# A change to a kernel

A Trainium2 kernel in raw Bass. Each change is traced through the code before it is run; then its result is given, and at the end why.

## The inputs

From the reference program:

~~~python
D_MODEL = 2048
BATCH = 1
SEQ = 512
DEPTH = 1
DEC_BATCH = 8
DEC_SEQ = 4
PAST_LEN = 2048
PAGE_SIZE = 128
MIX_WIDTH = D_MODEL
MLA_WIDTH = MIX_WIDTH // 2
CMLP_WIDTH = MIX_WIDTH - MLA_WIDTH
V_HEAD = 128
MLA_HEADS = MLA_WIDTH // V_HEAD
QK_NOPE = 128
QK_ROPE = 64
Q_RANK = 512
KV_RANK = 256
CHUNK = 128
CMLP_GW = 128
CMLP_GROUPS = CMLP_WIDTH // CMLP_GW
D_IN = Q_RANK + KV_RANK + QK_ROPE + 2 * CMLP_WIDTH
MEM_LEN = 256
MEM_HEADS = 4
MEM_HD = 128
MEM_INNER = MEM_HEADS * MEM_HD
D_FF = 4 * D_MODEL
Q_BLOCK = 128
ROPE_THETA = 10000.0
EPS = 1e-6
MLA_SCALE = (QK_NOPE + QK_ROPE) ** -0.5
kernel_name = 'hymba_mla_chunkmlp_decoder_step'
~~~

The reference program's inputs, by name, type and shape:

~~~text
x_prompt: float32 [1, 512, 2048]
x_sample: float32 [8, 4, 2048]
cache_kv_latent: float32 [1, 160, 128, 256]
cache_k_rope: float32 [1, 160, 128, 64]
cache_mem_k: float32 [1, 8, 256, 4, 128]
cache_mem_v: float32 [1, 8, 256, 4, 128]
page_table: int32 [8, 16]
mem_prompt: float32 [1, 256, 2048]
norm_mix_g: float32 [1, 2048]
w_in: float32 [1, 2048, 2880]
q_norm_g: float32 [1, 512]
w_q_up: float32 [1, 512, 1536]
kv_norm_g: float32 [1, 256]
w_uk: float32 [1, 256, 8, 128]
w_uv: float32 [1, 256, 8, 128]
v_norm_g: float32 [1, 1024]
w_spatial: float32 [1, 8, 128, 128]
b_spatial: float32 [1, 8, 128]
attn_out_g: float32 [1, 1024]
cmlp_out_g: float32 [1, 1024]
w_out: float32 [1, 2048, 2048]
norm_mem_g: float32 [1, 2048]
mem_in_g: float32 [1, 2048]
w_mem_q: float32 [1, 2048, 512]
w_mem_k: float32 [1, 2048, 512]
w_mem_v: float32 [1, 2048, 512]
w_mem_o: float32 [1, 512, 2048]
norm_ffn_g: float32 [1, 2048]
w_ffn_up: float32 [1, 2048, 8192]
w_ffn_down: float32 [1, 8192, 2048]
final_norm_g: float32 [2048]
~~~

## The kernel

This version passes the check below. Parts that the changes do not touch are left out, as marked.

~~~python
from contextlib import ExitStack
import concourse.bass as bass
from concourse import mybir
F32 = mybir.dt.float32
F32R = mybir.dt.float32r
I32 = mybir.dt.int32
ALU = mybir.AluOpType
ACT = mybir.ActivationFunctionType
AX = mybir.AxisListType.X
P = 128
D = 2048
KD = D // P
NP, NB, TS = 512, 8, 4
NS = NB * TS
TOK = NP + NS
HALF = TOK // 2
HEADS, ROPE, RT = 8, 64, 2
PAST, PAGE = 2048, 128
PAGES = PAST // PAGE
QUART = PAGES // 4
# ... lines 21 to 29 left out
Z_Q, Z_KV, Z_PE, Z_V, Z_U, Z_TILES = 0, 4, 6, 7, 15, 23
# ... lines 31 to 73 left out
C_ID, C_ONE, C_COS, C_SIN = 0, 128, 256, 256 + TOK
C_CAUSAL = C_SIN + TOK
C_TRIL = C_CAUSAL + 128
C_BLOCK = C_TRIL + 128
C_NEW = C_BLOCK + NS
C_STACK = C_NEW + NB * NS
C_GROUP = C_STACK + 128
N_CONST = C_GROUP + 4
class Chain:
    def __init__(self, eng, sem):
        self.eng, self.sem, self.n, self.loop = eng, sem, 0, None
    def __call__(self, ins):
        ins.then_inc(self.sem, 1)
        self.n += 1
        self.eng.wait_ge(self.sem, self.n if self.loop is None else self.loop + self.n)
# ... lines 89 to 94 left out
def trunk(nc, w_stream, x_t, mem_t, gains, consts, w_sp_t, w_sp_4, b_sp, w_uk_t, w_uv_p, pool_t, pool_n,
          pages, mem_k_t, mem_v_p, y_t, kv_t, pe_t, mk_t, mv_p, cv_t, x_keep, h_keep, h_sums):
    with ExitStack() as ctx:
        ctx.enter_context(nc.sbuf_tensor("arena", [P, 53200], F32))
        ARENA = 16512
        at_end = [ARENA]
        def place(name, shape, dt, at):
            size = 4
            for s in shape[1:]:
                size *= s
            assert at % 32 == 0 and at + size <= 229344, (name, at, size)
            return nc.alloc_sbuf_tensor_at(name, shape, dt, offset=at)
# ... lines 107 to 117 left out
        C = fixed("consts_sb", [P, N_CONST])
        G = fixed("gains_sb", [P, N_GAINS])
        ACCA = place("head_square_sum", [P, TOK], F32, ARENA + 13312)
        S_AT = at_end[0]
        RX = fixed("rstd_x", [P, TOK])
        TMP_AT = at_end[0]
        TMP = [fixed(f"square{s}", [P, TOK]) for s in range(2)]
        ACC_AT = at_end[0]
        ACC = fixed("square_sum", [P, TOK])
        S = place("sample_probs", [P, 512], F32, S_AT)
# ... lines 128 to 131 left out
        KS = fixed("latent_sample", [P, RT, NS])
        PES = fixed("k_rope_sample", [P, NS])
# ... lines 134 to 139 left out
        HM, HN, HS, HR = HM2[:, 0:4], HN2[:, 0:4], HS2[:, 0:4], HR2[:, 0:4]
        QA = fixed("q_abs_batch", [P, RT, NS])
        QR = fixed("q_rope_batch", [P, NS])
        SNW = place("new_scores", [NS, NS], F32, S_AT + 2048)
        PNW = place("new_probs", [NS, NS], F32, S_AT + 2176)
        SMX = fixed("sample_part_max", [P, 2])
        SMQ = fixed("sample_quarter_max", [P, 1])
        SMB = fixed("sample_quarter_spread", [P, 4])
        SM = fixed("sample_max", [P, 1])
        SB = fixed("sample_bias", [P, 1])
        SS = fixed("sample_sum", [P, 2])
# ... lines 151 to 160 left out
        TB = at_end[0]
        T = TOK * 4
        XG = place("xg", [P, 2, KD, TOK], F32R, TB)
        Z = place("z", [P, Z_TILES, TOK], F32, TB + 32 * T)
        X = place("x", [P, KD, TOK], F32, TB + 32 * T)
        MR = place("mem_raw", [P, KD, MEM], F32, TB + 55 * T)
        WT = place("w_spatial_sb", [P, 8, 128], F32, TB + 136064)
        W4 = place("w_spatial4_sb", [NS, 8, NS], F32, TB + 140160)
        BS = place("b_spatial_sb", [P, 8, 128], F32, TB + 141184)
        MKO = place("mem_k_out", [P, MH, MEM], F32, TB + 67 * T)
        MVO = place("mem_v_out", [P, MB, 512], F32, TB + 149888)
        RB = place("rstd_b", [P, TOK], F32, TB + 71 * T)
# ... lines 173 to 179 stand in the diff
        KK = place("k_heads", [P, HEADS, NP], F32, TB + 63552)
        VV = place("v_heads", [P, 4, 1024], F32, TB + 79936)
        PR = place("probs", [P, 1280], F32, TB + 96320)
# ... lines 183 to 189 stand in the diff
        PTH = []
        off = 45056
        for kb, w in enumerate((512, 384, 256, 256)):
            PTH.append(place(f"probs_t{kb}", [P, 2, w], F32R, TB + off))
            off += 8 * w
        PST = place("sample_probs_t", [P, QUART, 4 * NS], F32, TB + 56320)
        SO = place("sample_latent_rows", [P, RT * 128], F32, ARENA + 12288)
        WUK = place("w_uk_sb", [P, HEADS, 256], F32, TB + 55 * T)
# ... lines 198 to 260 left out
        SQX = {o: place(f"out_squares{o}", [P, 2, TOK], F32, TB + at * T) for o, at in ((3, 55), (4, 57), (5, 59), (6, 62))}
        TERM_BANK = (4, 5, 6, 0, 1, 2, 3)
        SPREAD = (NS + TS) * NB
        QMK = place("mem_q_spread", [P, MH, SPREAD], F32, S_AT)
        PMK = [place("mem_probs_spread", [P, MH, SPREAD], F32, S_AT + 4608), QMK]
        MS = place("mem_sample_probs", [P, MEM], F32, TB + 133632)
        MOR = place("mem_sample_rows", [P, 128], F32, QAS_AT + 512)
# ... lines 268 to 276 stand in the diff
        ld_x = [sem(f"loaded_x{c}") for c in range(4)]
        ld_w = [sem(f"loaded_unit_slot{s}") for s in range(4)]
        ld_kt = [sem(f"loaded_page_cols{q}") for q in range(4)]
        ld_nat = sem("loaded_page_rows")
        w_hi, w_lo, w_used = sem("unit_hi"), sem("unit_lo"), sem("unit_used")
# ... lines 282 to 289 left out
        pj_hi, pj_lo = sem("proj_hi"), sem("proj_lo")
# ... lines 291 to 294 left out
        stg_q, stg_k, stg_v, sc, nb, ex, pn = [
            sem(n) for n in ("head_q_staged head_k_staged head_v_staged head_scored head_bias_ready head_exp "
                             "head_probs_ready").split()]
        qk_hi, v_hi = sem("head_qk_hi"), sem("head_v_hi")
        pt, pt_hi, pt_lo, pv, h_out = [sem(n) for n in "probs_t probs_t_hi probs_t_lo head_valued head_out".split()]
        qst, kt_used, s_loc, s_top, sn, s_bias, sex, s_t, pst, pvs, s_rows, s_cols, ol = [
# ... lines 301 to 341 left out
        def _(sp):
# ... lines 343 to 390 left out
            def store_hidden(j):
                sp.wait_ge(h_sq, j + 1)
                sp.dma_start(h_keep[:, bass.ds(j * 2, 2), :], HO[:, :, :]).then_inc(st_h, 16)
            def store_sums(j):
                sp.wait_ge(h_sum, j + 1)
                sp.dma_start(h_sums[:, bass.ds(j * 4, 4), :], HSB[:, :, :]).then_inc(st_s, 16)
# ... lines 397 to 494 left out
        def _(act):
# ... lines 496 to 499 left out
            act.dma_start(C[:, :], consts).then_inc(ld_c, 16)
# ... lines 501 to 505 left out
            def hi(n):
# ... lines 507 to 509 left out
                nc.scalar.copy(HL[n % 2][:, 0, :, :], RAW[:, n % 4, :, :]).then_inc(w_hi, 1)
            def hi_loop(i, k, first, per=4):
# ... lines 512 to 514 left out
                nc.scalar.copy(HL[n % 2][:, 0, :, :], RAW[:, n % 4, :, :]).then_inc(w_hi, 1)
            def square(name, k, src, w=TOK):
                if k == 0:
# ... lines 518 to 520 left out
                    nc.scalar.activation(ACC[:, 0:w], src, ACT.Square).then_inc(sq, 1)
# ... lines 522 to 526 left out
                nc.scalar.activation(TMP[k % 2][:, 0:w], src, ACT.Square).then_inc(sq, 1)
# ... lines 528 to 542 left out
            for k in range(KD):
                act.wait_ge(ld_x[k // 4], 16)
                nc.scalar.activation(XG[:, 0, k, :], X[:, k, :], ACT.Copy, scale=G[:, k:k + 1]).then_inc(xg_hi, 1)
# ... lines 546 to 565 left out
            def gelus(first, n):
                for k in range(first, first + n):
                    act.wait_ge(t_out, Z_V + k + 1)
                    nc.scalar.activation(Z[:, Z_V + k, :], Z[:, Z_V + k, :], ACT.Gelu_apprx_tanh).then_inc(gelu, 1)
            def squares(name, first, n, at):
                for k in range(first, first + n):
                    act.wait_ge(t_out, at + k + 1)
# ... lines 573 to 602 left out
            act.dma_start(kv_t, Z[:, Z_KV:Z_KV + RT, :]).then_inc(st_out, 16)
            act.dma_start(pe_t, Z[0:ROPE, Z_PE, :]).then_inc(st_out, 16)
            for n in range(42, 48):
                hi(n)
            for k in range(KD):
                act.wait_ge(m_scaled, 16)
                act.wait_ge(w_used, U_MEMK)
                nc.scalar.copy(MHL[:, 0, k, :], MR[:, k, :]).then_inc(m_hi, 1)
            hi(48)
            def proj_hi(dst, src, ready, value):
                act.wait_ge(ready, value)
                nc.scalar.copy(dst, src).then_inc(pj_hi, 1)
# ... lines 615 to 627 left out
            act.dma_start(cv_t, Z[:, Z_V:Z_V + 8, NP:TOK]).then_inc(st_out, 16)
# ... lines 629 to 646 left out
            act.dma_start(WUV[:, :, :], w_uv_p).then_inc(ld_uv, 16)
            hi(72)
            hi(73)
            act.wait_ge(c_n, 8)
            def head_exp(h):
# ... lines 652 to 658 stand in the diff
            def sample_exp(b):
                act.wait_ge(s_bias, b + 1)
                nc.scalar.activation(S[:, :], PSUM[:, 4, :], ACT.Exp, bias=SB[:, :], scale=MLA_SCALE,
                                     accum_out=SS[:, 0:1])
# ... lines 663 to 693 stand in the diff
            stage_hi(1, 0, 1)
            with act.Fori(0, HEADS // 2 - 1) as i:
                attend_turn(i, 0, 2)
                attend_turn(i, 1, 2)
            attend_turn(HEADS // 2 - 1, 0, 1)
            attend_turn(HEADS // 2 - 1, 1, 0)
            for k in range(8):
# ... lines 701 to 703 left out
                nc.scalar.copy(XG[:, 0, k, :], Z[:, Z_U + k, :]).then_inc(a_hi, 1)
# ... lines 705 to 708 left out
            for k in range(8):
                act.wait_ge(a_n, k + 1)
                nc.scalar.copy(XG[:, 0, 8 + k, :], Q[:, k, :]).then_inc(a_hi, 1)
# ... lines 712 to 721 left out
            def split_hi(name, first):
                for k in range(KD):
                    act.wait_ge(w_used, first)
# ... lines 725 to 729 left out
            nc.scalar.copy(KMH[:, 0, :, :], KMR[:, :, :]).then_inc(kmh, 1)
            hi(106)
            nc.scalar.copy(VMH[:, 0, :, :], VMR[:, :, :]).then_inc(kmh, 1)
# ... lines 733 to 736 left out
            def mem_q_hi(h):
# ... lines 738 to 740 left out
                nc.scalar.copy(QMH[h % 2][:, 0, :], QM[:, h, 0:NP]).then_inc(qmh, 1)
# ... lines 742 to 756 left out
            def prompt_probs_hi(h):
                for mb in range(MB):
                    act.wait_ge(mpt, 2 * h + mb + 1)
                    nc.scalar.copy(PTM[:, 0, mb, :], PSUM[:, 4 + mb, :]).then_inc(mpth, 1)
# ... lines 761 to 776 left out
            for k in range(MH):
                act.wait_ge(mo, k + 1)
                nc.scalar.copy(OMH[:, 0, k, 0:NP], QM[:, k, 0:NP]).then_inc(oh, 1)
            act.wait_ge(ms_q, 1)
            nc.scalar.copy(OMH[:, 0, :, NP:TOK], QM[:, :, NP:TOK]).then_inc(oh, 1)
            def x3_square(k):
# ... lines 783 to 786 left out
                nc.scalar.activation(dst[:, :], X[:, k, :], ACT.Square).then_inc(x3_sq, 1)
# ... lines 788 to 817 left out
            def x_last_hi(i):
                act.wait_ge(z_sum, i + 1)
                nc.scalar.copy(x_term(i, 4, 0), x_last_raw(i)).then_inc(z_hi, 1)
            def up_blocks_hi(j, r):
                act.wait_ge(ld_u[r % 4], (j + (r // 4 + 1)) * 16)
                act.wait_ge(w_used, j * 4 + (U_SEVEN + r - 1))
                nc.scalar.copy(HLA[r % 2][:, 0, :, :], UW[:, r % 4, 2:8, :]).then_inc(u_hi, 1)
            def up_sums_hi(j, r):
                s = r % 2
                act.wait_ge(u_sum, j * 4 + (r + 1))
                nc.scalar.copy(HLU[s][:, 0, :, :], UW[:, 4 + s, :, :]).then_inc(w_hi, 1)
            def hidden_square(j):
                act.wait_ge(u_relu, j * 2 + 2)
                nc.scalar.activation(HO[:, :, :], HO[:, :, :], ACT.Square).then_inc(h_sq, 1)
# ... lines 832 to 866 left out
            def up_copy(j, n):
                bank, dst, free = ((0, 0, 5), (2, 2, 7), (3, 3, 6), (4, 4, 7))[n]
# ... lines 869 to 909 left out
            def out_square(k, o):
# ... lines 911 to 917 left out
                nc.scalar.activation(dst[:, :, :], XO[o][:, :, :], ACT.Square).then_inc(o_sq, 1)
# ... lines 919 to 944 left out
        def _(dve):
            step = Chain(dve, vch)
            tt, ts, stt = nc.vector.tensor_tensor, nc.vector.tensor_scalar, nc.vector.scalar_tensor_tensor
# ... lines 948 to 951 left out
            dve.sem_inc(pt_lo, 1)
# ... lines 953 to 955 left out
            dve.sem_inc(ol, 1)
            dve.sem_inc(h_out, 1)
            dve.wait_ge(ld_g, 16)
            def accumulate(name, w=TOK):
                for k in range(1, SQUARED[name]):
# ... lines 961 to 963 left out
                    tt(ACC[:, 0:w], ACC[:, 0:w], TMP[k % 2][:, 0:w], ALU.add).then_inc(added, 1)
            def split_lo(name, base):
                for k in range(KD):
                    dve.wait_ge(xg_hi, base + k + 1)
                    g = GAINS[name] + k
                    stt(XG[:, 1, k, :], X[:, k, :], G[:, g:g + 1], XG[:, 0, k, :].bitcast(F32), ALU.mult,
                        ALU.subtract).then_inc(xg_lo, 1)
# ... lines 971 to 979 left out
            def z_out(g):
                dve.wait_ge(w_used, 2 * (g + 1))
                tt(two(Z[:, g, :]), banks(g), two(RX[:, :]), ALU.mult).then_inc(t_out, 1)
# ... lines 983 to 996 left out
            def rope(t):
# ... lines 998 to 1001 left out
                dve.wait_ge(vch, step.n)
# ... lines 1003 to 1005 left out
            def normed(name, k, at, done):
                g = GAINS[name] + k
                stt(Z[:, at + k, :], Z[:, at + k, :], G[:, g:g + 1], RB[:, :], ALU.mult, ALU.mult).then_inc(done, 1)
            dve.wait_ge(ld_c, 16)
            for g in range(5, Z_TILES):
# ... lines 1011 to 1023 left out
                if g == 11:
                    rope(Z[:, Z_PE, :]).then_inc(pe_n, 1)
                if g == 12:
# ... lines 1027 to 1029 left out
                    nc.vector.tensor_copy(PES[0:ROPE, :], Z[0:ROPE, Z_PE, NP:TOK]).then_inc(ks_ok, 1)
# ... lines 1031 to 1043 left out
            for k in range(KD):
                dve.wait_ge(m_hi, k + 1)
                tt(MHL[:, 1, k, :], MR[:, k, :], MHL[:, 0, k, :].bitcast(F32), ALU.subtract).then_inc(m_lo, 1)
# ... lines 1047 to 1050 left out
            def proj_lo(n, dst, src, hi_part):
                dve.wait_ge(pj_hi, n)
                tt(dst, src, hi_part.bitcast(F32), ALU.subtract).then_inc(pj_lo, 1)
# ... lines 1054 to 1058 left out
            for k in range(2):
                proj_lo(k + 1, QG[:, 1, k, :], Z[:, Z_Q + k, :], QG[:, 0, k, :])
            mem_k_out(0)
            for k in range(2, 4):
                proj_lo(k + 1, QG[:, 1, k, :], Z[:, Z_Q + k, :], QG[:, 0, k, :])
            mem_k_out(1)
            for n in range(4):
# ... lines 1066 to 1072 stand in the diff
            mem_k_out(3)
            for n in range(2):
                dve.wait_ge(tr, 9 + n)
                nc.vector.tensor_copy(VTS[:, 512 * n:512 * n + 512], PSUM[0:NS, 4 + n, :]).then_inc(tr_out, 1)
            dve.wait_ge(tr, 11)
            nc.vector.tensor_copy(KNAT[0:NS, :], PSUM[0:NS, 6, 0:256]).then_inc(tr_out, 1)
            dve.wait_ge(gelu, 16)
            for g in range(8):
# ... lines 1081 to 1084 left out
                tt(Z[:, Z_U + g, 0:NP], Z[:, Z_U + g, 0:NP], TMP[g % 2][:, 0:NP], ALU.mult).then_inc(mix_out, 1)
            dve.wait_ge(mix, 9)
            dve.wait_ge(mix_out, 8)
            for b in range(NB):
                last = tt(TMP[0][:, 0:8 * NS].rearrange("p (g s) -> p g s", g=8)[:, :, TS * b:TS * b + TS],
                          PSUM[:, 4, 0:8 * NS].rearrange("p (g s) -> p g s", g=8)[:, :, TS * b:TS * b + TS],
                          BS[:, :, 0:TS], ALU.add)
            step(last)
            tt(Z[:, Z_U:Z_U + 8, NP:TOK], Z[:, Z_U:Z_U + 8, NP:TOK],
# ... lines 1094 to 1099 stand in the diff
                    dve.wait_ge(half_used, j // 2 + 1)
                else:
                    dve.wait_ge(w_used, U_QUP + j // 2 + 1)
                tile = 8 + j if j < 4 else j - 4
                nc.vector.tensor_copy(two(Q[:, tile, :]), banks(g)).then_inc(t_out, 1)
# ... lines 1105 to 1108 left out
            for j in range(2, 12):
# ... lines 1110 to 1112 left out
                if j in (6, 7, 9, 10):
# ... lines 1114 to 1117 left out
                    rope(Q[:, 8 + r, :]).then_inc(q_ready, 1)
            dve.wait_ge(t_out, G_QUP + 12)
            dve.wait_ge(st_out, 48)
            def c_norm(k):
                g = GAINS["c"] + k
                stt(Z[:, Z_U + k, :], Z[:, Z_U + k, :], G[:, g:g + 1], RX[:, :], ALU.mult, ALU.mult).then_inc(c_n, 1)
            for h in range(4):
                dve.wait_ge(sc, h + 1)
                g = G_KV + h
                nc.vector.tensor_copy(KK[:, h, :], PSUM[:, 2 * (g % 2), :]).then_inc(t_out, 1)
            for kb in range(4):
                dve.wait_ge(sc, 5 + kb)
                g = G_KV + 4 + kb
                nc.vector.tensor_copy(VV[:, kb, 0:512], PSUM[:, 2 * (g % 2), :]).then_inc(t_out, 1)
                c_norm(kb)
            for h in range(4, 8):
                dve.wait_ge(sc, 9 + h - 4)
                g = G_KV + 8 + h - 4
                nc.vector.tensor_copy(KK[:, h, :], PSUM[:, 2 * (g % 2), :]).then_inc(t_out, 1)
            for kb in range(4):
                dve.wait_ge(sc, 13 + kb)
                g = G_KV + 12 + kb
                nc.vector.tensor_copy(VV[:, kb, 512:1024], PSUM[:, 2 * (g % 2), :]).then_inc(t_out, 1)
                c_norm(4 + kb)
            dve.wait_ge(q_ready, 4)
            for h in range(HEADS):
                src = Q[ROPE * (h % 2):ROPE * (h % 2) + ROPE, 8 + h // 2, NP:TOK].rearrange("p (b t) -> p b t", b=NB)
                last = nc.vector.tensor_copy(QRS[:, :, h, :], src)
            step(last)
            dve.wait_ge(t_out, G_KV + 16)
            def stage_q(h, pair, hp, link):
# ... lines 1149 to 1160 stand in the diff
                tt(KH[:, 1:2, :], sk, KH[:, 0:1, :].bitcast(F32), ALU.subtract).then_inc(stg_k, 1)
            def stage_v(h, link):
                src = VV[:, :, bass.ds(h * 128, 128)]
                link(ts(VH[:, 0, :, :], src, 1.0, None, ALU.mult))
                tt(VH[:, 1, :, :], src, VH[:, 0, :, :].bitcast(F32), ALU.subtract).then_inc(stg_v, 1)
            def stage_sample(b):
                ts(QA[:, :, :], QAS[:, :, bass.ds(b, 1), :, :].rearrange("p r a h t -> p r (a h t)"), 1.0, None,
# ... lines 1168 to 1189 stand in the diff
            stage_q(0, 0, 0, step)
            stage_k(0, step)
            for r in range(RT):
                dve.wait_ge(qabs, r + 1)
                nc.vector.tensor_copy(QAS[:, r, :, :, :].rearrange("p b h t -> p h b t"),
                                      PSUM[:, 4 + r, 0:256].rearrange("p (h b t) -> p h b t", h=HEADS, b=NB))\
# ... lines 1196 to 1204 left out
            def normalise(h):
                dve.wait_ge(ex, h + 1)
                step(nc.vector.reciprocal(HR[:, :], HS[:, :]))
                for qb in range(4):
                    p_ = PR[:, P_AT[qb]:P_AT[qb] + 128 * (qb + 1)]
                    done = ts(p_, p_, HR[:, qb:qb + 1], None, ALU.mult)
                done.then_inc(pn, 1)
            def stage_lo(h, pair, hp):
                r, o = slice(ROPE * hp, ROPE * hp + ROPE), slice(ROPE - ROPE * hp, P - ROPE * hp)
# ... lines 1214 to 1258 stand in the diff
                    done = ts(OL[:, r, :, bass.ds(h * TS, TS)],
# ... lines 1260 to 1273 stand in the diff
            dve.wait_ge(uvs_out, 1)
            q_s = Q[:, 0:HEADS, NP:TOK]
            step(tt(PR[:, 0:HEADS * NS].rearrange("p (h s) -> p h s", h=HEADS), q_s, q_s, ALU.mult))
            nc.vector.tensor_reduce(ACCA[:, NP:TOK], PR[:, 0:HEADS * NS].rearrange("p (h s) -> p s h", h=HEADS), AX,
                                    ALU.add).then_inc(sum_ok, 1)
            for k in range(8):
                dve.wait_ge(a_hi, k + 1)
                tt(XG[:, 1, k, :], Z[:, Z_U + k, :], XG[:, 0, k, :].bitcast(F32), ALU.subtract).then_inc(a_lo, 1)
            invert("a", RX)
            for k in range(9):
                if k < 8:
                    g = GAINS["a"] + k
                    stt(Q[:, k, :], Q[:, k, :], G[:, g:g + 1], RX[:, :], ALU.mult, ALU.mult).then_inc(a_n, 1)
# ... lines 1287 to 1290 left out
            def residual_loop(first_g, done, units_per_pair, trips, tiles=2):
                with dve.Fori(0, trips) as i:
                    step.enter(i, 2 * tiles)
                    for k in range(tiles):
# ... lines 1295 to 1298 left out
                        tt(x2, x2, banks(g), ALU.add).then_inc(t_out, 1)
# ... lines 1300 to 1312 left out
            tt(KMH[:, 1, :, :], KMR[:, :, :], KMH[:, 0, :, :].bitcast(F32), ALU.subtract).then_inc(kml, 1)
            dve.wait_ge(kmh, 2)
            tt(VMH[:, 1, :, :], VMR[:, :, :], VMH[:, 0, :, :].bitcast(F32), ALU.subtract).then_inc(kml, 1)
# ... lines 1316 to 1328 left out
            def prompt_max(h):
# ... lines 1330 to 1333 left out
                ts(HN2[:, s:s + 4], HM2[:, s:s + 4], -MEM_SCALE, None, ALU.mult).then_inc(mnb, 1)
# ... lines 1335 to 1342 left out
            def prompt_probs_lo(h):
                for mb in range(MB):
                    dve.wait_ge(mpth, 2 * h + mb + 1)
                    tt(PTM[:, 1, mb, :], PSUM[:, 4 + mb, :], PTM[:, 0, mb, :].bitcast(F32), ALU.subtract)                        .then_inc(mptl, 1)
# ... lines 1347 to 1372 left out
            ts(MBI[:, 0:1], MM[:, 0:1], -MEM_SCALE, None, ALU.mult).then_inc(ms_bias, 1)
            prompt_out(3)
            for k in range(2):
                dve.wait_ge(oh, k + 1)
                tt(OMH[:, 1, k, 0:NP], QM[:, k, 0:NP], OMH[:, 0, k, 0:NP].bitcast(F32), ALU.subtract).then_inc(olo, 1)
# ... lines 1378 to 1382 left out
            for k in range(2, MH):
                dve.wait_ge(oh, k + 1)
                tt(OMH[:, 1, k, 0:NP], QM[:, k, 0:NP], OMH[:, 0, k, 0:NP].bitcast(F32), ALU.subtract).then_inc(olo, 1)
            step(nc.vector.reciprocal(MSR[:, 0:1], MSS[:, 0:1]))
            dve.wait_ge(ms_v, 1)
            ts(MOR[:, :], PSUM[:, 7, 0:128], MSR[:, 0:1], None, ALU.mult).then_inc(ms_rows, 1)
# ... lines 1389 to 1391 left out
            tt(OMH[:, 1, :, NP:TOK], QM[:, :, NP:TOK], OMH[:, 0, :, NP:TOK].bitcast(F32), ALU.subtract)                .then_inc(olo, 1)
            def residual(k):
                dve.wait_ge(*((w_used, U_MEMO + k // 2 + 1) if k % 2 else (half_used, 7 + k // 2)))
                x2 = two(X[:, k, :])
                tt(x2, x2, banks(G_MEMO + k), ALU.add).then_inc(t_out, 1)
            def x3_add_square(k):
# ... lines 1398 to 1400 left out
                tt(ACC[:, :], ACC[:, :], TMP[k % 2][:, :], ALU.add).then_inc(x3_add, 1)
# ... lines 1402 to 1413 left out
            def x_sums_made(i):
# ... lines 1415 to 1420 left out
                stt(s2, b0, gb, s5, ALU.mult, ALU.subtract).then_inc(x_sum, 1)
# ... lines 1422 to 1426 left out
            def x_last_made(i):
# ... lines 1428 to 1430 left out
                stt(x_last_raw(i), b1, gb, a1, ALU.mult, ALU.subtract).then_inc(z_sum, 1)
# ... lines 1432 to 1441 left out
            def up_sums(j, r):
                s, at = r % 2, r % 4
# ... lines 1444 to 1676 left out
        def _(pe):
            mm = nc.tensor.matmul
# ... lines 1679 to 1827 left out
            for group in range(2):
                n = U_KV + 2 * group
                pe.wait_ge(w_lo, n + 5)
                for h in range(4):
# ... lines 1832 to 1837 left out
                    last.then_inc(sc, 1)
                pe.wait_ge(sc, 8 * group + 4)
                pe.sem_inc(w_used, 1)
                pe.wait_ge(w_lo, n + 6)
                for kb in range(4):
# ... lines 1843 to 1849 left out
                    last.then_inc(sc, 1)
                pe.wait_ge(sc, 8 * group + 8)
# ... lines 1852 to 1854 left out
            for r in range(RT):
                for h in range(HEADS):
                    last = mm(PSUM[:, 4 + r, NS * h:NS * h + NS], WUK[:, h, 128 * r:128 * r + 128], Q[:, h, NP:TOK],
                              start=True, stop=True)
# ... lines 1859 to 1876 stand in the diff
                for q in range(4):
                    pe.wait_ge(ld_kt[q], (b + 1) * (16 * QUART))
                for r in range(RT):
                    for q in range(4):
                        mm(PSUM[NS * q:NS * q + NS, 4, :], QA[:, r, :], KT[q][:, :, 128 * r:128 * r + 128],
                           start=r == 0, stop=False)
                for q in range(4):
# ... lines 1884 to 1903 stand in the diff
                    pe.wait_ge(pt_lo, h * 4 + (kb + 2))
                    q0 = min(128 * kb, 256)
                    for n3, (vp, pp) in enumerate(PASSES):
# ... lines 1907 to 1920 stand in the diff
                    for q in range(4):
                        mm(PSUM[NS * q:NS * q + NS, 7, 0:256], PST[:, kb, NS * q:NS * q + NS],
                           NAT[:, QUART * q + kb, :], start=kb == 0, stop=kb == QUART - 1 and q > 0)
                mm(PSUM[0:NS, 7, 0:256], PNT[:, :], KNAT[:, :], start=False, stop=True).then_inc(pvs, 1)
                if not final:
                    page_scores(h + 1)
                pe.wait_ge(s_rows, h + 1)
                for r in range(RT):
# ... lines 1929 to 1935 stand in the diff
                attend_turn(i, 1, False)
            attend_turn(HEADS // 2 - 1, 0, False)
            attend_turn(HEADS // 2 - 1, 1, True)
            pe.wait_ge(ld_uv, 16)
            pe.wait_ge(ol, NB + 1)
            for h in range(HEADS):
                for r in range(RT):
                    last = mm(PSUM[:, 4, NS * h:NS * h + NS], WUV[:, r, 128 * h:128 * h + 128], OL[:, r, h, :],
                              start=r == 0, stop=r == RT - 1)
            last.then_inc(uvs, 1)
            pe.wait_ge(h_out, HEADS + 1)
            def out_half(half, k, i=None):
                n, g = 2 * half + k, G_OUT + k
                pe.wait_ge(w_lo, U_OUT + n + 5 if i is None else i * 4 + (U_OUT + n + 5))
                for blk in range(8):
                    if i is None:
                        pe.wait_ge(a_lo, 8 * half + blk + 1)
# ... lines 1953 to 2032 left out
            nc.tensor.transpose(PSUM[:, 7, 128:256], MOR[:, :], ident).then_inc(ms_f, 1)
# ... lines 2034 to 2145 left out
def kernel(x_prompt, x_sample, cache_kv_latent, cache_k_rope, cache_mem_k, cache_mem_v, page_table, mem_prompt,
# ... lines 2147 to 2197 left out
    half = ROPE // 2
# ... lines 2199 to 2260 left out
~~~

## The check

Each version is built for the chip and then run in the instruction-level simulator with its race detector on. The run must end, and the outputs must be finite and agree with the reference within bounds. A version can fail by a data race, a semaphore race, a deadlock, NaN or inf, wrong values, a read of memory that it has not written, or a refusal by the build. The simulator fills memory that was never written with NaN and refuses most reads of bytes that still belong to an earlier tile.

## Change 1, to the kernel above

~~~diff
--- before.py
+++ after.py
@@ -173,7 +173,8 @@
         MHL = place("mem_split", [P, 2, KD, MEM], F32R, TB)
         QG = place("q_split", [P, 2, 4, TOK], F32R, TB + 32768)
         KVH = place("latent_split", [P, 2, RT, TOK], F32R, TB + 50176)
-        PEH = place("k_rope_split", [P, NP], F32R, TB + 58880)
+        PEH = place("k_rope_hi", [P, NP], F32R, TB + 58880)
+        PEL = place("k_rope_lo", [P, NP], F32R, TB + 18432)
         VT = place("v_rows", [P, 4, 1024], F32, TB + 55 * T)
         VTS = place("v_rows_sample", [NS, 1024], F32, TB + 60928)
         Q = place("q_heads", [P, 12, TOK], F32, TB + 60 * T)
@@ -183,7 +184,7 @@
         KT = [place(f"page_cols{q}", [P, QUART, 384], F32, at)
               for q, at in enumerate((TB, TB + 6144, ARENA, ARENA + 6144))]
         QH = place("q_head_split", [P, 2, NP], F32R, TB + 12288)
-        QRH = place("q_rope_head_split", [P, 2, NP], F32R, TB + 16384)
+        QRH = place("q_rope_head_split", [P, NP], F32R, TB + 16384)
         KH = place("k_head_split", [P, 2, NP], F32R, TB + 20480)
         VH = place("v_head_split", [P, 2, 4, 128], F32R, TB + 24576)
         NAT = place("page_rows", [P, PAGES, 256], F32, TB + 28672)
@@ -268,9 +269,21 @@
         PSUM = ctx.enter_context(nc.psum_tensor("psum", [P, 8, 512], F32))
         ident, ones = C[:, C_ID:C_ID + 128], C[:, C_ONE:C_ONE + 128]
         stack, group = C[:, C_STACK:C_STACK + 128], C[:, C_GROUP:C_GROUP + 4]
+        def one(t):
+            return t.rearrange("p (a n) -> p a n", a=1)
         def first_bank(g):
             return 6 if g == 2 else 2 * (g % 2)
         P_AT = (0, 128, 384, 768)
+        Q_ORDER = (3, 0, 2, 1)
+        SCORE_AT = ((1, 0), (2, 0), (1, 128), (0, 0))
+        TRANS_AT = ((3, 0), (5, 0), (2, 256), (5, 384))
+        def scores(qb, first, last):
+            bank, at = SCORE_AT[qb]
+            return PSUM[:, bank, at + first:at + last]
+        def probs_block(kb, first, last):
+            bank, at = TRANS_AT[kb]
+            return PSUM[:, bank, at + first - 128 * kb:at + last - 128 * kb]
+        causal = C[:, C_CAUSAL:C_CAUSAL + 128]
         ld_c, ld_g, ld_m, ld_sp, ld_uk, ld_uv, ld_x2, ld_mk, ld_cv, ld_pg = [
             sem(f"loaded_{n}") for n in "consts gains mem spatial w_uk w_uv x_again mem_kv mem_cache_v page_ids".split()]
         ld_ck = sem("loaded_mem_cache_k")
@@ -652,7 +665,7 @@
                 act.wait_ge(nb, h + 1)
                 for qb in range(4):
                     n = (qb + 1) * 128
-                    last = nc.scalar.activation(PR[:, P_AT[qb]:P_AT[qb] + n], PSUM[:, qb, 0:n], ACT.Exp,
+                    last = nc.scalar.activation(PR[:, P_AT[qb]:P_AT[qb] + n], scores(qb, 0, n), ACT.Exp,
                                                 bias=HN[:, qb:qb + 1], scale=MLA_SCALE,
                                                 accum_out=HS[:, qb:qb + 1])
                 last.then_inc(ex, 1)
@@ -663,31 +676,32 @@
                 nc.scalar.activation(PNW[:, :], SNW[:, :], ACT.Exp, bias=SB[0:NS, :], scale=MLA_SCALE,
                                      accum_out=SS[0:NS, 1:2]).then_inc(sex, 1)
             def stage_hi(h, pair, hp):
-                r, o = slice(ROPE * hp, ROPE * hp + ROPE), slice(ROPE - ROPE * hp, P - ROPE * hp)
-                sr = Q[r, bass.ds(pair + 8, 1), 0:NP]
+                r = slice(ROPE * hp, ROPE * hp + ROPE)
                 nc.scalar.activation(QH[:, 0:1, :], Q[:, bass.ds(h, 1), 0:NP], ACT.Copy)
                 nc.scalar.activation(KH[:, 0:1, :], KK[:, bass.ds(h, 1), :], ACT.Copy)
-                nc.scalar.activation(QRH[o, 0:1, :], sr, ACT.Copy)
-                nc.scalar.activation(QRH[r, 0:1, :], sr, ACT.Copy).then_inc(qk_hi, 1)
+                nc.scalar.activation(one(QRH[r, :]), Q[r, bass.ds(pair + 8, 1), 0:NP], ACT.Copy).then_inc(qk_hi, 1)
             def attend_turn(i, hp, left):
                 h = i * 2 + hp
                 for kb in range(4):
                     w = NP - 128 * kb
                     act.wait_ge(pt, h * 4 + (kb + 1))
                     lo = 0 if kb < 3 else 128
-                    nc.scalar.copy(PTH[kb][:, 0, lo:lo + w], PSUM[:, kb, 128 * kb:NP]).then_inc(pt_hi, 1)
+                    nc.scalar.copy(PTH[kb][:, 0, lo:lo + w], probs_block(kb, 128 * kb, NP)).then_inc(pt_hi, 1)
                 sample_exp(h)
-                if left > 0:
-                    act.wait_ge(pv, h + 1)
-                    nc.scalar.activation(VH[:, 0, :, :], VV[:, :, bass.ds((h + 1) * 128, 128)], ACT.Copy)\
-                        .then_inc(v_hi, 1)
+                if left > 1:
+                    act.wait_ge(sc, h * 4 + 24)
+                    stage_hi(h + 2, i + 1, hp)
                 act.wait_ge(s_t, h + 1)
-                nc.scalar.copy(PST[:, :, :], PSUM[:, 5, :].rearrange("p (g q) -> p g q", g=QUART))
+                nc.scalar.copy(PST[:, :, :], PSUM[:, 4, :].rearrange("p (g q) -> p g q", g=QUART))
                 nc.scalar.copy(PNT[0:NS, :], PSUM[0:NS, 7, 256:256 + NS]).then_inc(pst, 1)
                 if left > 0:
                     head_exp(h + 1)
-                if left > 1:
-                    stage_hi(h + 2, i + 1, hp)
+                act.wait_ge(pv, h + 1)
+                nc.scalar.activation(Q[:, bass.ds(h, 1), 0:NP], PSUM[:, 6:7, :], ACT.Copy)
+                nc.scalar.activation(TMP[1][:, 0:NP], PSUM[:, 6, :], ACT.Square).then_inc(h_out, 1)
+                if left > 0:
+                    nc.scalar.activation(VH[:, 0, :, :], VV[:, :, bass.ds((h + 1) * 128, 128)], ACT.Copy)\
+                        .then_inc(v_hi, 1)
             head_exp(0)
             act.wait_ge(stg_k, 1)
             act.wait_ge(stg_q, 1)
@@ -1066,7 +1080,6 @@
                 v_rows(n)
             for k in range(RT):
                 proj_lo(5 + k, KVH[:, 1, k, :], Z[:, Z_KV + k, :], KVH[:, 0, k, :])
-            proj_lo(7, PEH[ROPE:P, :], Z[ROPE:P, Z_PE, 0:NP], PEH[ROPE:P, :])
             mem_k_out(2)
             for n in range(4, 8):
                 v_rows(n)
@@ -1094,6 +1107,7 @@
                TMP[0][:, 0:8 * NS].rearrange("p (g s) -> p g s", g=8), ALU.mult).then_inc(mix_out, 1)
             dve.wait_ge(w_used, U_MEMV + 8)
             nc.vector.tensor_copy(MVO[:, :, :], PSUM[:, 2:4, :]).then_inc(t_out, 1)
+            proj_lo(7, PEL[:, :], Z[:, Z_PE, 0:NP], PEH[:, :])
             def q_out(j):
                 g = G_QUP + j
                 if j % 2 == 0:
@@ -1149,12 +1163,9 @@
                 r, o = slice(ROPE * hp, ROPE * hp + ROPE), slice(ROPE - ROPE * hp, P - ROPE * hp)
                 sq_, sr = Q[:, bass.ds(h, 1), 0:NP], Q[r, bass.ds(pair + 8, 1), 0:NP]
                 ts(QH[:, 0:1, :], sq_, 1.0, None, ALU.mult)
-                ts(QRH[o, 0:1, :], sr, 1.0, None, ALU.mult)
-                link(ts(QRH[r, 0:1, :], sr, 1.0, None, ALU.mult))
+                link(ts(one(QRH[r, :]), sr, 1.0, None, ALU.mult))
                 tt(QH[:, 1:2, :], sq_, QH[:, 0:1, :].bitcast(F32), ALU.subtract)
-                for half in (o, r):
-                    last = tt(QRH[half, 1:2, :], sr, QRH[r, 0:1, :].bitcast(F32), ALU.subtract)
-                last.then_inc(stg_q, 1)
+                tt(one(QRH[o, :]), sr, one(QRH[r, :]).bitcast(F32), ALU.subtract).then_inc(stg_q, 1)
             def stage_k(h, link):
                 sk = KK[:, bass.ds(h, 1), :]
                 link(ts(KH[:, 0:1, :], sk, 1.0, None, ALU.mult))
@@ -1168,22 +1179,17 @@
                    ALU.mult)
                 ts(QR[0:ROPE, :], QRS[:, bass.ds(b, 1), :, :].rearrange("p a h t -> p (a h t)"), 1.0, None,
                    ALU.mult).then_inc(qst, 1)
-            causal = C[:, C_CAUSAL:C_CAUSAL + 128]
             def head_bias(h):
-                dve.wait_ge(sc, h + 17)
-                for qb in range(4):
-                    d = PSUM[:, qb, 128 * qb:128 * qb + 128]
-                    last = tt(d, d, causal, ALU.add)
-                step(last)
-                for qb in range(4):
-                    last = nc.vector.reduce_max(HM[:, qb:qb + 1], PSUM[:, qb, 0:128 * (qb + 1)], AX)
+                for n, qb in enumerate(Q_ORDER):
+                    dve.wait_ge(sc, h * 4 + (17 + n))
+                    last = nc.vector.reduce_max(HM[:, qb:qb + 1], scores(qb, 0, 128 * (qb + 1)), AX)
                 step(last)
                 ts(HN[:, :], HM[:, :], -MLA_SCALE, None, ALU.mult).then_inc(nb, 1)
             def sample_part_max(b):
                 dve.wait_ge(kt_used, b + 2)
                 nc.vector.reduce_max(SMX[:, 0:1], PSUM[:, 4, :], AX)
                 dve.wait_ge(sn, b + 1)
-                step(tt(SNW[:, :], PSUM[0:NS, 5, 0:NS], C[0:NS, bass.ds(b * NS + C_NEW, NS)], ALU.add))
+                step(tt(SNW[:, :], PSUM[0:NS, 7, 384:384 + NS], C[0:NS, bass.ds(b * NS + C_NEW, NS)], ALU.add))
                 step(nc.vector.reduce_max(SMX[0:NS, 1:2], SNW[:, :], AX))
                 step(nc.vector.reduce_max(SMQ[:, :], SMX[:, :], AX))
                 ts(SMB[:, :], group, SMQ[:, 0:1], None, ALU.mult).then_inc(s_loc, 1)
@@ -1214,45 +1220,37 @@
                 sr = Q[r, bass.ds(pair + 8, 1), 0:NP]
                 dve.wait_ge(qk_hi, h)
                 tt(QH[:, 1:2, :], Q[:, bass.ds(h, 1), 0:NP], QH[:, 0:1, :].bitcast(F32), ALU.subtract)
-                for half in (o, r):
-                    last = tt(QRH[half, 1:2, :], sr, QRH[r, 0:1, :].bitcast(F32), ALU.subtract)
-                last.then_inc(stg_q, 1)
+                tt(one(QRH[o, :]), sr, one(QRH[r, :]).bitcast(F32), ALU.subtract).then_inc(stg_q, 1)
                 tt(KH[:, 1:2, :], KK[:, bass.ds(h, 1), :], KH[:, 0:1, :].bitcast(F32), ALU.subtract).then_inc(stg_k, 1)
             normalise(0)
+            stage_lo(1, 0, 1)
             sample_part_max(0)
-            def attend_turn(i, hp, last):
+            def attend_turn(i, hp, left):
                 h = i * 2 + hp
-                nxt, pair = (h + 1, i) if hp == 0 else (h + 1, i + 1)
                 for kb in range(4):
                     dve.wait_ge(pt_hi, h * 4 + (kb + 1))
                     lo = 0 if kb < 3 else 128
                     w = NP - 128 * kb
-                    tt(PTH[kb][:, 1, lo:lo + w], PSUM[:, kb, 128 * kb:NP],
+                    tt(PTH[kb][:, 1, lo:lo + w], probs_block(kb, 128 * kb, NP),
                        PTH[kb][:, 0, lo:lo + w].bitcast(F32), ALU.subtract).then_inc(pt_lo, 1)
                 dve.wait_ge(s_top, h + 1)
-                step(nc.vector.reduce_max(SM[:, :], PSUM[:, 5, NS:NS + 4], AX))
+                step(nc.vector.reduce_max(SM[:, :], PSUM[:, 7, 416:420], AX))
                 ts(SB[:, :], SM[:, :], -MLA_SCALE, None, ALU.mult).then_inc(s_bias, 1)
-                if not last:
-                    stage_lo(nxt, pair, 1 - hp)
-                    stage_sample(nxt)
-                dve.wait_ge(pv, h + 1)
-                ts(Q[:, bass.ds(h, 1), 0:NP], PSUM[:, 6:7, :], 1.0, None, ALU.mult).then_inc(h_out, 1)
-                if not last:
-                    dve.wait_ge(v_hi, nxt)
-                    tt(VH[:, 1, :, :], VV[:, :, bass.ds(nxt * 128, 128)], VH[:, 0, :, :].bitcast(F32), ALU.subtract)\
-                        .then_inc(stg_v, 1)
-                dve.wait_ge(h_out, h + 2)
-                q_h = Q[:, bass.ds(h, 1), 0:NP]
-                step(tt(TMP[1][:, 0:NP].rearrange("p (a n) -> p a n", a=1), q_h, q_h, ALU.mult))
-                step(tt(ACCA[:, 0:NP], ACCA[:, 0:NP], TMP[1][:, 0:NP], ALU.add))
-                if not last:
+                if left > 0:
+                    stage_sample(h + 1)
                     head_bias(h + 1)
+                if left > 1:
+                    stage_lo(h + 2, i + 1, hp)
+                if left > 0:
+                    normalise(h + 1)
                 dve.wait_ge(pvs, h + 2)
                 step(nc.vector.reduce_sum(ST[:, :], PSUM[:, 7, 300:302], AX))
                 step(nc.vector.reciprocal(SR[:, :], ST[:, :]))
                 ts(SO[:, :], PSUM[:, 7, 0:256], SR[:, :], None, ALU.mult).then_inc(s_rows, 1)
-                if not last:
-                    normalise(h + 1)
+                if left > 0:
+                    dve.wait_ge(v_hi, h + 1)
+                    tt(VH[:, 1, :, :], VV[:, :, bass.ds((h + 1) * 128, 128)], VH[:, 0, :, :].bitcast(F32), ALU.subtract)\
+                        .then_inc(stg_v, 1)
                     sample_part_max(h + 1)
                 dve.wait_ge(s_cols, h + 1)
                 for r in range(RT):
@@ -1260,14 +1258,16 @@
                               PSUM[:, 7, 320 + 32 * r:352 + 32 * r].rearrange("p (h t) -> p h t", h=HEADS),
                               1.0, None, ALU.mult)
                 done.then_inc(ol, 1)
-            PER = 2 * 11
+                dve.wait_ge(h_out, h + 2)
+                step(tt(ACCA[:, 0:NP], ACCA[:, 0:NP], TMP[1][:, 0:NP], ALU.add))
+            PER = 2 * 9
             with dve.Fori(0, HEADS // 2 - 1) as i:
                 step.enter(i, PER)
-                attend_turn(i, 0, False)
-                attend_turn(i, 1, False)
+                attend_turn(i, 0, 2)
+                attend_turn(i, 1, 2)
                 step.leave(HEADS // 2 - 1)
-            attend_turn(HEADS // 2 - 1, 0, False)
-            attend_turn(HEADS // 2 - 1, 1, True)
+            attend_turn(HEADS // 2 - 1, 0, 1)
+            attend_turn(HEADS // 2 - 1, 1, 0)
             dve.wait_ge(uvs, 1)
             nc.vector.tensor_copy(Q[:, 0:HEADS, NP:TOK], PSUM[:, 4, 0:HEADS * NS].rearrange("p (h s) -> p h s", h=HEADS))\
                 .then_inc(uvs_out, 1)
@@ -1859,18 +1859,19 @@
                 last.then_inc(qabs, 1)
             pe.wait_ge(qabs_out, 2)
             pe.wait_ge(t_out, G_KV + 16)
-            def head_scores(hp, h1):
+            def head_scores(h1, between=None):
                 pe.wait_ge(stg_q, h1)
                 pe.wait_ge(stg_k, h1)
-                for qb in range(4):
+                for n, qb in enumerate(Q_ORDER):
                     w = max(256, 128 * (qb + 1))
                     for n3, (qp, kp) in enumerate(PASSES):
-                        mm(PSUM[:, qb, 0:w], QH[:, qp, 128 * qb:128 * qb + 128], KH[:, kp, 0:w], start=n3 == 0,
+                        mm(scores(qb, 0, w), QH[:, qp, 128 * qb:128 * qb + 128], KH[:, kp, 0:w], start=n3 == 0,
                            stop=False)
-                    for part in range(2):
-                        last = mm(PSUM[:, qb, 0:w], QRH[:, part, 128 * qb:128 * qb + 128], PEH[:, 0:w], start=False,
-                                  stop=part == 1)
-                last.then_inc(sc, 1)
+                    for part in (PEH, PEL):
+                        mm(scores(qb, 0, w), QRH[:, 128 * qb:128 * qb + 128], part[:, 0:w], start=False, stop=False)
+                    mm(scores(qb, 128 * qb, 128 * qb + 128), ident, causal, start=False, stop=True).then_inc(sc, 1)
+                    if n == 0 and between is not None:
+                        gather_max(between)
             def page_scores(b):
                 pe.wait_ge(qst, b + 1)
                 pe.wait_ge(pst, b + 1)
@@ -1884,20 +1885,29 @@
                     last = mm(PSUM[NS * q:NS * q + NS, 4, :], QR[:, :], KT[q][:, :, 256:384], start=False, stop=True)
                 last.then_inc(kt_used, 1)
                 for r in range(RT):
-                    mm(PSUM[0:NS, 5, 0:NS], QA[:, r, :], KS[:, r, :], start=r == 0, stop=False)
-                mm(PSUM[0:NS, 5, 0:NS], QR[:, :], PES[:, :], start=False, stop=True).then_inc(sn, 1)
+                    mm(PSUM[0:NS, 7, 384:384 + NS], QA[:, r, :], KS[:, r, :], start=r == 0, stop=False)
+                mm(PSUM[0:NS, 7, 384:384 + NS], QR[:, :], PES[:, :], start=False, stop=True).then_inc(sn, 1)
             def gather_max(b):
                 pe.wait_ge(s_loc, b + 1)
-                mm(PSUM[:, 5, NS:NS + 4], stack, SMB[:, :], start=True, stop=True).then_inc(s_top, 1)
+                mm(PSUM[:, 7, 416:420], stack, SMB[:, :], start=True, stop=True).then_inc(s_top, 1)
             def attend_turn(i, hp, final):
                 h = i * 2 + hp
                 pe.wait_ge(pn, h + 1)
                 for kb in range(4):
                     for qb in range(kb, 4):
-                        last = nc.tensor.transpose(PSUM[:, kb, 128 * qb:128 * qb + 128],
+                        last = nc.tensor.transpose(probs_block(kb, 128 * qb, 128 * qb + 128),
                                                    PR[:, P_AT[qb] + 128 * kb:P_AT[qb] + 128 * kb + 128], ident)
                     last.then_inc(pt, 1)
-                gather_max(h)
+                if final:
+                    gather_max(h)
+                else:
+                    head_scores(h + 2, h)
+                pe.wait_ge(sex, h + 1)
+                pe.wait_ge(ol, h + 1)
+                for kb in range(QUART):
+                    nc.tensor.transpose(PSUM[:, 4, 128 * kb:128 * kb + 128], S[:, 128 * kb:128 * kb + 128], ident)
+                nc.tensor.transpose(PSUM[0:NS, 7, 256:256 + NS], PNW[:, :], ident[0:NS, 0:NS])
+                mm(PSUM[:, 7, 300:302], stack, SS[:, :], start=True, stop=True).then_inc(s_t, 1)
                 pe.wait_ge(h_out, h + 1)
                 pe.wait_ge(stg_v, h + 1)
                 for kb in range(4):
@@ -1907,14 +1917,6 @@
                         last = mm(PSUM[:, 6, q0:NP], VH[:, vp, kb, :], PTH[kb][:, pp, :],
                                   start=kb == 0 and n3 == 0, stop=kb == 3 and n3 == 2)
                 last.then_inc(pv, 1)
-                if not final:
-                    head_scores(1 - hp, h + 2)
-                pe.wait_ge(sex, h + 1)
-                pe.wait_ge(ol, h + 1)
-                for kb in range(QUART):
-                    nc.tensor.transpose(PSUM[:, 5, 128 * kb:128 * kb + 128], S[:, 128 * kb:128 * kb + 128], ident)
-                nc.tensor.transpose(PSUM[0:NS, 7, 256:256 + NS], PNW[:, :], ident[0:NS, 0:NS])
-                mm(PSUM[:, 7, 300:302], stack, SS[:, :], start=True, stop=True).then_inc(s_t, 1)
                 pe.wait_ge(pst, h + 2)
                 pe.wait_ge(ld_nat, (h + 1) * (16 * PAGES))
                 for kb in range(QUART):
@@ -1929,7 +1931,7 @@
                     last = mm(PSUM[:, 7, 320 + 32 * r:352 + 32 * r], SO[:, 128 * r:128 * r + 128],
                               stack[:, 0:NS], start=True, stop=True)
                 last.then_inc(s_cols, 1)
-            head_scores(0, 1)
+            head_scores(1)
             page_scores(0)
             with pe.Fori(0, HEADS // 2 - 1) as i:
                 attend_turn(i, 0, False)
~~~

### Trace

1. Hunks in order.
   - PEH becomes the hi part only; PEL is new at TB+18432, 2048 B.
   - QRH shrinks to [P, NP].
   - `SCORE_AT` and `TRANS_AT` remap scores to banks 1, 2, 1, 0 and transposed probabilities to banks 3, 5, 2, 5.
   - ACT: `head_exp` reads through `scores`. `stage_hi` writes one QRH half. `attend_turn` is reordered, takes over the `h_out` increment, and squares into TMP[1].
   - DVE: `proj_lo(7)` moves and writes PEL. The causal add goes. `head_bias` waits on `sc` per block. `attend_turn` is reordered and PER becomes 18.
   - PE: `sc` rises 4 per head, causal is added by a matmul, sample transposes move to bank 4, and new scores and the gathered max move to bank 7.

2. PEL space and life. QRH is TB+16384..18432, PEL 18432..20480, and KH starts at 20480, so these are disjoint. MHL covers TB..TB+32768 and contains PEL. The move puts `proj_lo(7, ...)` after `dve.wait_ge(w_used, U_MEMV + 8)`, so the memory projections that read MHL are over. Its source, Z tile 6, is TB+82688..84864; VV (TB+79936 on) overwrites it only later, behind DVE's waits on `sc`. The hi write of PEH and the PE waits on `pj_lo` are left out. The printed lines close this.

3. Rope arithmetic. QRH holds hi in rows r and lo in rows o. Multiplying by PEH and then PEL gives (hi+lo)·hi + (hi+lo)·lo. This needs both halves of Z_PE to hold the key; the removed line read `Z[ROPE:P, Z_PE, 0:NP]` as the partner of the top half. `stage_lo` reads both inputs at r and writes o, so the two SBUF inputs share a quadrant. The values agree.

4. Counts.
   - Before head 0's scores `sc` is 16. Head 0 takes it to 20, and head h+1 ends at 4h+24, which is ACT's wait `h * 4 + 24`.
   - DVE waits 17..20 for head 0, 33..36 for head 4 and 45..48 for head 7. These agree.
   - DVE steps per turn: SM 1, head_bias 1, reciprocal 1, sum and reciprocal 2, sample_part_max 3, ACCA 1. That is 9, and PER = 18 fits.
   - `qk_hi` reaches h+2 after `stage_hi(h+2)`, matching `dve.wait_ge(qk_hi, h)` for that head.

5. Could the new turn deadlock? Take turn 0.
   - PE waits pn 1, transposes, then needs stg_q and stg_k 2, given by `stage_lo(1, 0, 1)` before the loop.
   - `gather_max(0)` needs s_loc 1, from `sample_part_max(0)`. DVE then gives s_bias, and ACT gives sex.
   - PE gives `s_t`, ACT copies, and `head_exp(1)` gets nb from `head_bias(1)`. PE runs PV, and ACT gives h_out 2.
   - DVE's pvs 2 follows pst 2. Turn 3 has the same shape. The last turn uses a plain `gather_max(h)` and stages nothing.
   No cycle is found.

6. `h_out` now has two sources: `dve.sem_inc(h_out, 1)` once, then ACT. PE's wait for 1 at head 0 can be met only by DVE, because ACT's first increment follows `pv` 1, which follows that wait. No ambiguity.

7. TMP[1]: ACT squares head h+1 only after `sample_exp(h+1)`, which waits on a s_bias that DVE gives after `step(tt(ACCA...))` of turn h. The reuse is ordered. PR: `head_exp(h+1)` waits nb, which follows sc of matmuls queued after the transposes that read PR. MATMULs complete in program order, as the Trainium skill's TensorE page states. Ordered.

8. Bytes of qb 0 and qb 2. Block 0 writes `w = max(256, 128)` columns, bank 1 0:256. Block 2 lies at 128:512 and starts later, overwriting the spill in 128:256. Its `start` clears the bank's bits but not its data, and block 0's group is already closed. The values survive.

9. Is bank 1 free of two engines at once? The order is 3, 0, 2, 1. Block 0 ends with `mm(scores(qb, 128 * qb, 128 * qb + 128), ident, causal, ...).then_inc(sc, 1)`, making sc 18 for head 0. DVE passes `dve.wait_ge(sc, h * 4 + (17 + n))` with n=1 and runs `reduce_max(HM[:, 0:1], scores(0, 0, 128))`, reading bank 1 0:128 on all partitions. PE goes straight on to block 2 with `mm(scores(2, 0, 384), ...)`, writing bank 1 128:512. Between the two blocks PE has no wait: `between` applies only at n == 0. Nothing orders the DVE read against the PE writes. The columns are disjoint, yet the Trainium skill's PSUM page says a TensorE write and a VectorE read in one bank × quadrant collide even at disjoint columns, raise `PSUM_COLLISION` and spoil the read. The replaced code used bank `qb` per block and waited for all four. This is a bank conflict, and it is present for every head.

10. Transposes. kb 1 fills bank 5 0:384 and gives `pt` 2. ACT then copies `probs_block(1, 128, 512)`, and DVE subtracts from it. PE continues to kb 2 in bank 2 and kb 3 at bank 5 384:512, with no wait on pt_hi or pt_lo. ACT or DVE reads bank 5 while PE may write it. Next, `head_scores(h + 2, h)` writes block 1 into bank 2 0:256 while kb 2's copy may still read bank 2 256:512. These are unordered too. The old kb banks were four separate ones.

11. Bank 7. After `pvs`, PE runs `page_scores(h + 1)`, which writes `PSUM[0:NS, 7, 384:384 + NS]`. DVE, released by the same pvs, reads bank 7 300:302 and 0:256. The page_scores waits are qst and pst, which do not follow those reads. The old target was bank 5. In the other direction, after s_rows PE writes 320:384 while DVE's `sample_part_max(h+1)` reads 384:416. Also unordered.

12. Bank 4 holds: `pe.wait_ge(sex, h + 1)` stands between ACT's read of the page scores and the new transposes into bank 4, and `pst` stands before the next page scores. Bank 3 is rewritten only after pn h+2, which follows DVE's reads.

13. Weighing. Bytes, counts and waits agree; the conflicts of steps 9 to 11 remain, and no semaphore orders them. Step 9 is met first, at head 0, before the loop: PE's block 2 follows block 0 immediately as DVE's maximum is released. What stays open is whether the detector judges by bank or by bytes, since none of these pairs shares a byte. The old code kept such pairs in separate banks or behind waits, down to `ol` before bank 7. The forecast is a data race in the form of a PSUM bank conflict.

Verdict before the run: it fails with a data race (chance of passing: 32 in 100).

### Result

The version failed with a data race.

~~~text
PsumBankConflict: PSUM bank conflict (core 0): DVE READ(psum) and the earlier PE WRITE(psum) both use PSUM bank 1, partitions 0-31, and nothing orders them: the earlier instruction is PE instruction #3007 and engine DVE is only synchronized with PE instructions through #3001.
Prior Instruction I-11988 :  PE Matmult out=[dt.float32@psum_set+896:[[4096, 128], [1, 128]]] in=[dt.float32@consts_sb_52_set+1344:[[2020, 128], [1, 128]], dt.float32@consts_sb_52_set:[[2020, 128], [1, 128]]] start_tensor_calc=False stop_tensor_calc=True tile_size=(128, 128) tile_position=(0, 0)  update:S[head_scored]++1
Current Instruction I-6251 : DVE TensorReduce wait:S[head_scored]>=18 out=[dt.float32@head_max_65_set:[[8, 128], [1, 1]]] in=[dt.float32@psum_set+512:[[4096, 128], [1, 128]]] op=AluOpType.max axis=AxisListType.X 
~~~

## Trying a fix

Step 9 found it: PE #3007 writes `psum_set+896`, which is qb 2's causal block in bank 1, while DVE, released at `head_scored` 18, reads qb 0 at +512. The repair must order every shared bank, so steps 10 and 11 are mended too.

~~~diff
--- before.py
+++ after.py
@@ -685,5 +685,7 @@
                 for kb in range(4):
                     w = NP - 128 * kb
-                    act.wait_ge(pt, h * 4 + (kb + 1))
+                    act.wait_ge(pt, h * 4 + (1 if kb == 0 else 4))
+                    if kb == 3:
+                        act.wait_ge(pt_lo, h * 4 + 3)
                     lo = 0 if kb < 3 else 128
                     nc.scalar.copy(PTH[kb][:, 0, lo:lo + w], probs_block(kb, 128 * kb, NP)).then_inc(pt_hi, 1)
@@ -1182,5 +1184,5 @@
             def head_bias(h):
                 for n, qb in enumerate(Q_ORDER):
-                    dve.wait_ge(sc, h * 4 + (17 + n))
+                    dve.wait_ge(sc, h * 4 + (17 + (2 if n == 1 else n)))
                     last = nc.vector.reduce_max(HM[:, qb:qb + 1], scores(qb, 0, 128 * (qb + 1)), AX)
                 step(last)
@@ -1865,4 +1867,6 @@
                 for n, qb in enumerate(Q_ORDER):
                     w = max(256, 128 * (qb + 1))
+                    if qb == 1 and between is not None:
+                        pe.wait_ge(pt_lo, between * 4 + 4)
                     for n3, (qp, kp) in enumerate(PASSES):
                         mm(scores(qb, 0, w), QH[:, qp, 128 * qb:128 * qb + 128], KH[:, kp, 0:w], start=n3 == 0,
@@ -1885,8 +1889,10 @@
                     last = mm(PSUM[NS * q:NS * q + NS, 4, :], QR[:, :], KT[q][:, :, 256:384], start=False, stop=True)
                 last.then_inc(kt_used, 1)
+                pe.wait_ge(s_rows, b)
                 for r in range(RT):
                     mm(PSUM[0:NS, 7, 384:384 + NS], QA[:, r, :], KS[:, r, :], start=r == 0, stop=False)
                 mm(PSUM[0:NS, 7, 384:384 + NS], QR[:, :], PES[:, :], start=False, stop=True).then_inc(sn, 1)
             def gather_max(b):
+                pe.wait_ge(ol, b + 1)
                 pe.wait_ge(s_loc, b + 1)
                 mm(PSUM[:, 7, 416:420], stack, SMB[:, :], start=True, stop=True).then_inc(s_top, 1)
@@ -1927,4 +1933,5 @@
                 if not final:
                     page_scores(h + 1)
+                    pe.wait_ge(s_loc, h + 2)
                 pe.wait_ge(s_rows, h + 1)
                 for r in range(RT):
~~~

Bank 1 is read only after `sc` 19. `pt_lo` guards bank 2, and `pt` with `pt_lo` guards bank 5, including ACT's read beside DVE's. In bank 7, `s_rows`, `s_loc` and `ol` separate DVE's reads from PE's writes, the gathered maximum included. Each wait names an increment whose producer needs nothing later from the waiter, so no cycle appears. The remaining risk is a conflict through left-out lines or a fault that the early stop hid. Chance of passing: 82 in 100.

The patched version passed the check.

The passing run confirms that the patched order satisfies the race detector and leaves no deadlock or wrong value; it was not run on a chip. The patch cures the reported conflict at its source. It also adds order beyond that pair: ACT's copy of kb 1 waits for all four transposed blocks, and PE holds the `s_cols` matmuls until `s_loc` h + 2. The waits for banks 2, 5 and 7 were not tested alone, so none is proven necessary.

## Why change 1 failed

The deciding rule is in the message (same bank and partitions, nothing ordering them) and in the Trainium skill's PSUM page: a TensorE write and a VectorE read in one bank and quadrant collide even at disjoint columns. The replaced kernel gave each block its own bank and waited once for all four.

By that page a chip is harmed too when the two overlap in time: the collision raises an error and mostly returns wrong data to the reader.

The trace in hindsight. Step 9 decided it. Step 11 gives the `page_scores` waits as `qst` and `pst` and misses its waits on `ld_kt`, whose source is not printed. The doubt left in step 13, whether the detector judges by bank or by bytes, is settled: it judges by bank, since the reported columns share no byte.

Steps 10 and 11 named further conflicts that no message confirms. The patched version orders them with waits and keeps `SCORE_AT` and `TRANS_AT` as they were. It also orders two pairs that the trace did not name: ACT's copy of kb 3 beside DVE's read of kb 1 in bank 5, and the write of `gather_max` beside DVE's earlier read of bank 7 320:384.

Step 2 rested partly on left-out lines for the hi write of PEH and PE's `pj_lo` waits, so its sentence that the printed lines close this claims too much.

To carry over. When score blocks are packed two to a PSUM bank and one wait is split into a wait per block, check that every PE write to that bank on the partitions read is ordered before or after the read, not only the writes to the reader's own columns. Either the reader waits for the write, as for bank 1 here, or PE waits for the read, as for bank 2.
